# A change to a kernel

A Trainium2 kernel in raw Bass. Each change is traced through the code before it is run; then its result is given, and at the end why.

## The inputs

From the reference program:

~~~python
D_MODEL = 2048
BATCH = 1
SEQ = 256
DEPTH = 1
CHUNK = 64
N_META = 16
ATT_HEADS = 16
ATT_HEAD_DIM = 128
ATT_WIDTH = ATT_HEADS * ATT_HEAD_DIM
CONV_WIDTH = D_MODEL
CONV_GROUPS = 16
CONV_K = 3
Q_BLOCK = 128
EPS = 1e-6
_IN_SIZES = (ATT_WIDTH, ATT_WIDTH, ATT_WIDTH, ATT_HEADS, ATT_WIDTH,
             CONV_WIDTH, CONV_WIDTH, CONV_WIDTH, CONV_WIDTH, D_MODEL, D_MODEL)
N_IN = 4 * ATT_WIDTH + ATT_HEADS + 4 * CONV_WIDTH + 2 * D_MODEL
kernel_name = "fox_shortconv_gated_hybrid_block"
_drawn_inputs = setup_inputs
def setup_inputs(seed: int = 0) -> dict:
    key = jax.random.key(seed)
    ks = jax.random.split(key, 11)
    f32 = jnp.float32
    x = jax.random.normal(ks[0], (BATCH, SEQ, D_MODEL), f32)
    meta_tokens = jax.random.normal(ks[1], (N_META, D_MODEL), f32)
    norm_gain = 1.0 + 0.01 * jax.random.normal(ks[2], (DEPTH, D_MODEL), f32)
    w_in = jax.random.normal(ks[3], (DEPTH, D_MODEL, N_IN), f32) * D_MODEL ** -0.5
    b_f = (jnp.linspace(1.0, 6.0, ATT_HEADS, dtype=f32)[None, :]
           + 0.1 * jax.random.normal(ks[4], (DEPTH, ATT_HEADS), f32))
    conv_w = jax.random.normal(ks[5], (DEPTH, CONV_K, CONV_WIDTH), f32) * CONV_K ** -0.5
    w_att_o = jax.random.normal(ks[6], (DEPTH, ATT_WIDTH, D_MODEL), f32) * ATT_WIDTH ** -0.5
    w_conv_o = jax.random.normal(ks[7], (DEPTH, CONV_WIDTH, D_MODEL), f32) * CONV_WIDTH ** -0.5
    w_out = jax.random.normal(ks[8], (DEPTH, D_MODEL, D_MODEL), f32) * D_MODEL ** -0.5
    final_gain = 1.0 + 0.01 * jax.random.normal(ks[9], (D_MODEL,), f32)
    return {"x": x, "meta_tokens": meta_tokens, "norm_gain": norm_gain, "w_in": w_in,
            "b_f": b_f, "conv_w": conv_w, "w_att_o": w_att_o, "w_conv_o": w_conv_o,
            "w_out": w_out, "final_gain": final_gain}
def setup_inputs(seed=0):
    import zlib
    import numpy as np
    out = dict(_drawn_inputs(seed))
    spreads = {}
    factors = {}
    for name, (base, spread) in spreads.items():
        noise = np.random.default_rng([zlib.crc32(name.encode()), seed]).standard_normal(out[name].shape)
        drawn = base * np.exp(spread * noise) if base else spread * noise
        out[name] = __import__('jax').numpy.asarray(drawn.astype(out[name].dtype))
    for name, factor in factors.items():
        out[name] = (out[name] * factor).astype(out[name].dtype)
    return out
~~~

## The kernel

This version passes the check below. Parts that the changes do not touch are left out, as marked.

~~~python
from contextlib import ExitStack
import concourse.bass as bass
from concourse import mybir
F32 = mybir.dt.float32
F32R = mybir.dt.float32r
ALU = mybir.AluOpType
ACT = mybir.ActivationFunctionType
AX = mybir.AxisListType
P = 128
D = 2048
SEQ = 256
META = 16
TOK = META + SEQ
HEADS = 16
DH = 128
TAPS = 3
EPS = 1e-6
SCALE = DH ** -0.5
NEG = -1e30
KT = D // P
PAIRS = KT // 2
CONV_TOK = SEQ + TAPS - 1
COL_Q, COL_K, COL_V, COL_F = 0, D, 2 * D, 3 * D
COL_Z = COL_F + HEADS
COL_U, COL_GB, COL_GC, COL_ZC = COL_Z + D, COL_Z + 2 * D, COL_Z + 3 * D, COL_Z + 4 * D
COL_MA, COL_MC = COL_Z + 5 * D, COL_Z + 6 * D
UNIT = 1024
RAW, RING, LEAD = 4, 8, 5
UK = 4
PER = KT // UK
N_CONV, N_F, N_MERGE, N_ATT, N_OUT = 4 * PER, 2, 2 * PER, 4 * PER, 2 * KT
U_CONV = 0
U_F = U_CONV + N_CONV * PAIRS
U_MC = U_F + N_F
U_ATT = U_MC + N_MERGE * PAIRS
U_MA = U_ATT + N_ATT * PAIRS
U_OUT = U_MA + N_MERGE * PAIRS
UNITS = U_OUT + N_OUT
OUT_STEP = 8
OUT_K = OUT_STEP // 2
HALF = 512
K0 = META + P
SC = K0 + TOK
OUT_BANK = (4, 0)
A, B, C, E = 0, 2, 4, 6
FREE_A = {"conv": 1, "mc": 1 + PAIRS, "att": 1 + 2 * PAIRS, "ma": 1 + 4 * PAIRS, "out": 1 + 5 * PAIRS}
FREE_B = FREE_A
FREE_C = {"conv": 1, "f": 1 + PAIRS, "att": 2 + PAIRS, "out": 2 + 3 * PAIRS}
FREE_E = {"conv": 1, "att": 1 + PAIRS, "out": 1 + 3 * PAIRS}
def hybrid_block(nc, x, meta_tokens, norm_gain, w_in, b_f, conv_w, w_att_o, w_conv_o, w_out,
                 final_gain, neg_c_dram, out):
    at = {}
    base = (nc.sbuf_base + 31) // 32 * 32
    def region(name, size):
        nonlocal base
        at[name] = base
        base += size
    region("h", 2 * KT * TOK * 4)
    region("o", 2 * KT * SEQ * 4)
    region("p", KT * SEQ * 4)
    region("m", 2 * KT * SEQ * 4)
# ... lines 62 to 65 left out
    def place(reg, name, shape, dtype=F32):
        t = nc.alloc_sbuf_tensor_at(name, shape, dtype, offset=at[reg])
        size = 4
        for s in shape[1:]:
            size *= s
        at[reg] += (size + 31) // 32 * 32
        return t
    misc = lambda name, shape, dtype=F32: place("misc", name, shape, dtype)
    ident = misc("ident", [P, P])
    chan_rows = misc("chan_rows", [(TAPS + 1) * KT, P])
    chan = misc("chan", [P, TAPS + 1, KT])
    bf = misc("bf", [HEADS, 1])
    mask = misc("mask", [P, SC])
    gate = misc("gate", [P, 2, SEQ])
    prod = misc("prod", [P, 2, SEQ])
    prod2 = misc("prod2", [P, 2, SEQ])
    sumsq = misc("sumsq", [P, 4])
    y_sumsq = misc("y_sumsq", [P, 2, 4])
    y_part = misc("y_part", [P, 2, 2])
    var = misc("var", [P, 4])
    minus_half = misc("minus_half", [P, 4])
    rstd = misc("rstd", [P, 4])
# ... lines 88 to 91 left out
    w_raw = place("raw", "w_raw", [P, RAW, UNIT])
    w_hi = place("hi", "w_hi", [P, RING, UNIT], F32R)
    w_lo = place("lo", "w_lo", [P, RING, UNIT], F32R)
    h_at, o_at, m_at = at["h"], at["o"], at["m"]
    x_nat = place("o", "x_nat", [P, 2, D])
    meta_nat = place("o", "meta_nat", [META, D])
    square0 = place("o", "square0", [P, D])
    square1 = place("m", "square1", [P, D])
    p_at = at["p"]
    square_meta = place("p", "square_meta", [META, D])
    at["o"], at["m"], at["p"] = o_at, m_at, p_at
# ... lines 103 to 132 left out
    p_lo = place("m", "p_lo", [P, 2, 3 * P], F32R)
    tail_hi = place("m", "tail_hi", [META, 2, 2 * META], F32R)
    tail_lo = place("m", "tail_lo", [META, 2, 2 * META], F32R)
    assert at["m"] <= m_at + 2 * KT * SEQ * 4
    at["m"] = m_at
    m_hi = place("m", "m_hi", [P, KT, SEQ], F32R)
    m_lo = place("m", "m_lo", [P, KT, SEQ], F32R)
    at["h"], at["o"] = h_at, o_at
    x_res = place("h", "x_res", [P, 2, D])
    gain_b = place("h", "gain_b", [P, D])
    y = place("o", "y", [P, 2, D])
    square2 = place("o", "square2", [P, 2, D])
    y_gain = place("p", "y_gain", [P, 2, D])
    assert at["misc"] <= nc.sbuf_usable_end
    with ExitStack() as ctx:
        ps = ctx.enter_context(nc.psum_tensor("ps", [P, 8, 512], F32))
        sem = lambda name: ctx.enter_context(nc.semaphore(name))
        x_landed = [sem(f"x_landed{t}") for t in range(3)]
        rows_landed = sem("rows_landed")
        bf_landed = sem("bf_landed")
        w_landed = [sem(f"w_landed{s}") for s in range(RAW)]
        w_rounded = sem("w_rounded")
        w_split = sem("w_split")
        w_used = sem("w_used")
        free = {A: sem("free_a"), B: sem("free_b"), C: sem("free_c"), E: sem("free_e")}
        consts = sem("consts")
        ones_made = sem("ones_made")
        ss_act, ss_dve = sem("ss_act"), sem("ss_dve")
        var_done, rstd_done = sem("var_done"), sem("rstd_done")
        normed = [sem(f"normed{t}") for t in range(3)]
        chan_t, chan_done = sem("chan_t"), sem("chan_done")
# ... lines 164 to 172 left out
        merge_step, m_rounded, m_split = sem("merge_step"), sem("m_rounded"), sem("m_split")
        y_ready = sem("y_ready")
        x_res_landed, gain_landed = sem("x_res_landed"), sem("gain_landed")
        y_added, y_ss, y_gained, y_partial, y_var, y_rstd = (
            sem("y_added"), sem("y_ss"), sem("y_gained"), sem("y_partial"), sem("y_var"), sem("y_rstd"))
        y_scaled = [sem("y_scaled_left"), sem("y_scaled_right")]
        stored = sem("stored")
        block = ctx.enter_context(nc.Block())
        CONV_STEPS = 4
        ATT_STEPS = 6
        LEFT, MID, RIGHT = slice(0, UNIT), slice(UNIT, UNIT + HALF), slice(UNIT + HALF, D)
        Y_PIECES = [(0, LEFT, 0), (1, LEFT, 0), (0, MID, 1), (0, RIGHT, 2), (1, MID, 1), (1, RIGHT, 2)]
        Y_READY = (2, 4, 5, 6, 7, 8)
        LEFT_GAINED = (1, 2)
        POOL_UNITS = 4
        def h_bank(k):
            return 2 + k % 6
        def count(i, per, c):
            return c if i is None else i * per + c
        @block.sync
        def _(sp):
            def load(i, per, c, src, k=UK):
                sp.wait_ge(w_split, count(i, per, c + 1))
                dst = w_raw[:, c % RAW, :].rearrange("p (k n) -> p k n", k=k)
                sp.dma_start(dst, src).then_inc(w_landed[c % RAW], 16)
            def load_stage(first, sources):
                per = PER * len(sources)
                with sp.Fori(1, PAIRS + 1) as i:
                    for j in range(per):
                        w_k, col = sources[j // PER]
                        rows = slice(j % PER * UK, j % PER * UK + UK)
                        load(i, per, first + j - per,
                             w_k[:, rows, bass.ds(i * (2 * P) + (col - 2 * P), 2 * P)])
            w_in_k, w_conv_k, w_att_k, w_out_k = (
                w.rearrange("(k p) n -> p k n", p=P) for w in (w_in, w_conv_o, w_att_o, w_out))
            for t in range(2):
                sp.dma_start(x_nat[:, t, :], x[t * P:(t + 1) * P, :]).then_inc(x_landed[t], 16)
            load_stage(U_CONV, [(w_in_k, COL_U), (w_in_k, COL_GC), (w_in_k, COL_GB), (w_in_k, COL_ZC)])
            for j in range(N_F):
                load(None, 0, U_F + j, w_in_k[:, j * 8:j * 8 + 8, COL_F:COL_F + P], k=8)
            load_stage(U_MC, [(w_in_k, COL_MC), (w_conv_k, 0)])
            load_stage(U_ATT, [(w_in_k, COL_K), (w_in_k, COL_Q), (w_in_k, COL_V), (w_in_k, COL_Z)])
            load_stage(U_MA, [(w_in_k, COL_MA), (w_att_k, 0)])
            with sp.Fori(0, N_OUT // OUT_STEP) as i:
                for j in range(OUT_STEP):
                    half = slice(j // OUT_K * UNIT, (j // OUT_K + 1) * UNIT)
                    load(i, OUT_STEP, U_OUT + j, w_out_k[:, bass.ds(i * OUT_K + j % OUT_K, 1), half], k=1)
            sp.wait_ge(w_used, RING + U_OUT)
            sp.dma_start(x_res[:], x.rearrange("(t p) d -> p t d", p=P)).then_inc(x_res_landed, 16)
            sp.dma_start(gain_b[:], final_gain.partition_broadcast(P)).then_inc(gain_landed, 16)
            for t in range(2):
                for c in range(2):
                    sp.wait_ge(y_scaled[c], t + 1)
                    cols = slice(c * UNIT, (c + 1) * UNIT)
                    sp.dma_start(out[t * P:(t + 1) * P, cols], y[:, t, cols]).then_inc(stored, 16)
            sp.wait_ge(stored, 4 * 16)
        @block.gpsimd
        def _(pool):
            nc.gpsimd.memset(ident[:], 1.0).then_inc(ones_made, 1)
            nc.gpsimd.memset(mask[:], 0.0).then_inc(ones_made, 1)
            nc.gpsimd.memset(minus_half[:], -0.5).then_inc(ones_made, 1)
            pool.wait_ge(ones_made, 3)
            nc.gpsimd.affine_select(out=ident[:], in_=ident[:], pattern=[[-1, P]], compare_op=ALU.is_equal,
                                    fill=0.0, base=0, channel_multiplier=1).then_inc(consts, 1)
            nc.gpsimd.affine_select(out=mask[:, 0:K0], in_=mask[:, 0:K0], pattern=[[-1, K0]],
                                    compare_op=ALU.is_ge, fill=NEG, base=META, channel_multiplier=1)
            nc.gpsimd.affine_select(out=mask[:, K0:SC], in_=mask[:, K0:SC], pattern=[[-1, TOK]],
                                    compare_op=ALU.is_ge, fill=NEG, base=K0, channel_multiplier=1
                                    ).then_inc(consts, 1)
            for n, (t, rows) in enumerate(((2, META), (0, P), (1, P))):
                pool.wait_ge(var_done, n + 1)
                nc.gpsimd.tensor_tensor(rstd[0:rows, t:t + 1], var[0:rows, t:t + 1], minus_half[0:rows, t:t + 1],
                                        ALU.pow).then_inc(rstd_done, 1)
                if n == 0:
                    pool.wait_ge(rstd_done, 1)
                    nc.gpsimd.tensor_scalar(meta_nat[:], meta_nat[:], rstd[0:META, 2:3], None, ALU.mult
                                            ).then_inc(normed[2], 1)
            for n in range(POOL_UNITS):
                pool.wait_ge(w_landed[n], 16)
                nc.gpsimd.tensor_copy(w_hi[:, n, :], w_raw[:, n, :]).then_inc(w_rounded, 1)
            pool.wait_ge(consts, 2)
            pool.sem_inc(bias_made, 1)
            with pool.Fori(0, PAIRS) as i:
                pool.wait_ge(bias_landed, i * 16 + 16)
                pool.wait_ge(free[C], i * 2 + FREE_C["att"])
                for b in range(2):
                    nc.gpsimd.tensor_tensor(bias[:, b, 0:K0], mask[:, 0:K0], neg_cb[:, b, 0:K0], ALU.add)
                    last = nc.gpsimd.tensor_tensor(bias[:, b, K0:SC], mask[:, K0:SC], neg_cb[:, b, :], ALU.add)
                last.then_inc(bias_made, 1)
            for t in range(2):
                pool.wait_ge(y_var, t + 1)
                nc.gpsimd.tensor_tensor(rstd[:, t:t + 1], var[:, t:t + 1], minus_half[:, t:t + 1],
                                        ALU.pow).then_inc(y_rstd, 1)
        @block.scalar
        def _(act):
            def round_unit(i, per, c):
                act.wait_ge(w_landed[c % RAW], count(i, per // RAW * 16, c // RAW * 16 + 16))
                act.wait_ge(w_used, count(i, per, c + 1))
                nc.scalar.copy(w_hi[:, c % RING, :], w_raw[:, c % RAW, :]).then_inc(w_rounded, 1)
            act.dma_start(meta_nat[:], meta_tokens).then_inc(x_landed[2], 16)
            act.dma_start(chan_rows[0:TAPS * KT, :], conv_w.rearrange("t (k p) -> (t k) p", p=P)).then_inc(rows_landed, 16)
            act.dma_start(chan_rows[TAPS * KT:(TAPS + 1) * KT, :], norm_gain.rearrange("a (k p) -> (a k) p", p=P)).then_inc(rows_landed, 16)
            act.dma_start(bf[:], b_f.rearrange("a h -> h a")).then_inc(bf_landed, 16)
            act.wait_ge(x_landed[0], 16)
            nc.scalar.activation(square0[:], x_nat[:, 0, :], ACT.Square, accum_out=sumsq[:, 0:1]).then_inc(ss_act, 1)
            act.wait_ge(x_landed[1], 16)
            nc.scalar.activation(square1[:], x_nat[:, 1, :], ACT.Square, accum_out=sumsq[:, 1:2]).then_inc(ss_act, 1)
            act.wait_ge(chan_done, 1)
            for k in range(KT):
                act.wait_ge(h_turned, k + 1)
                nc.scalar.activation(h_hi[:, k, :], ps[:, h_bank(k), 0:TOK], ACT.Copy,
                                     scale=chan[:, TAPS, k:k + 1]).then_inc(h_rounded, 1)
            act.wait_ge(w_rounded, POOL_UNITS)
            for n in range(POOL_UNITS, LEAD + 1):
                round_unit(None, 0, n)
            with act.Fori(0, PAIRS) as i:
                for j in range(1, N_CONV + 1):
                    round_unit(i, N_CONV, U_CONV + j + LEAD)
                    if j == PER:
                        act.wait_ge(w_used, count(i, N_CONV, RING + U_CONV + j))
                        nc.scalar.copy(u_sb[:], ps[:, A:A + 2, 0:CONV_TOK]).then_inc(free[A], 1)
                act.wait_ge(w_used, count(i, N_CONV, RING + U_CONV + N_CONV))
                nc.scalar.activation(gate[:], ps[:, E:E + 2, 0:SEQ], ACT.Sigmoid).then_inc(conv_sig, 1)
                act.wait_ge(conv_step, count(i, CONV_STEPS, 4))
# ... lines 297 to 313 left out
            with act.Fori(0, PAIRS) as i:
                for j in range(1, N_ATT + 1):
# ... lines 316 to 341 left out
                    if j == 15:
                        act.wait_ge(p_turned, count(i, 1, 1))
                        nc.scalar.copy(p_hi[:], ps[:, C:C + 2, 0:3 * P])
                        nc.scalar.copy(tail_hi[:], ps[0:META, C:C + 2, 3 * P:3 * P + 2 * META]
                                       ).then_inc(p_rounded, 1)
                act.wait_ge(w_used, count(i, N_ATT, RING + U_ATT + N_ATT))
                nc.scalar.activation(gate[:], ps[:, B:B + 2, 0:SEQ], ACT.Exp, scale=-1.0).then_inc(z_exp, 1)
                act.wait_ge(free[E], count(i, 2, FREE_E["att"] + 2))
                nc.scalar.copy(o_hi[:, bass.ds(i * 2, 2), :], prod2[:]).then_inc(o_rounded, 1)
            with act.Fori(0, PAIRS) as i:
                for j in range(1, N_MERGE + 1):
                    round_unit(i, N_MERGE, U_MA + j + LEAD)
                    if j == PER:
                        act.wait_ge(w_used, count(i, N_MERGE, RING + U_MA + j))
                        act.wait_ge(free[B], count(i, 1, FREE_B["ma"]))
                        nc.scalar.activation(gate[:], ps[:, A:A + 2, 0:SEQ], ACT.Sigmoid).then_inc(free[A], 1)
                act.wait_ge(merge_step, count(i, 1, 1))
                nc.scalar.copy(m_hi[:, bass.ds(i * 2, 2), :], prod2[:]).then_inc(m_rounded, 1)
            rest = UNITS - (U_OUT + 1 + LEAD)
            with act.Fori(0, rest // RING) as i:
                for j in range(RING):
                    round_unit(i, RING, U_OUT + 1 + LEAD + j)
            for n in range(UNITS - rest % RING, UNITS):
                round_unit(None, 0, n)
            for n, (t, cols, slot) in enumerate(Y_PIECES):
                act.wait_ge(y_added, n + 1)
                nc.scalar.activation(square2[:, t, cols], y[:, t, cols], ACT.Square,
                                     accum_out=y_sumsq[:, t, slot:slot + 1]).then_inc(y_ss, 1)
            for t in range(2):
                act.wait_ge(y_rstd, t + 1)
                act.wait_ge(y_gained, LEFT_GAINED[t])
                nc.scalar.activation(y[:, t, 0:UNIT], y_gain[:, t, 0:UNIT], ACT.Copy, scale=rstd[:, t:t + 1]
                                     ).then_inc(y_scaled[0], 1)
        @block.vector
        def _(dve):
            def split_unit(i, per, c):
                dve.wait_ge(w_rounded, count(i, per, c + 1))
                nc.vector.tensor_tensor(w_lo[:, c % RING, :], w_raw[:, c % RAW, :],
                                        w_hi[:, c % RING, :].bitcast(F32), ALU.subtract).then_inc(w_split, 1)
            dve.sem_inc(w_split, RAW)
            dve.sem_inc(w_used, RING)
            dve.wait_ge(x_landed[2], 16)
            nc.vector.tensor_tensor_reduce(out=square_meta[:], in0=meta_nat[:], in1=meta_nat[:], scale=1.0,
                                           scalar=0.0, op0=ALU.mult, op1=ALU.add,
                                           accum_out=sumsq[0:META, 2:3]).then_inc(ss_dve, 1)
            dve.wait_ge(ss_dve, 1)
            nc.vector.tensor_scalar(var[0:META, 2:3], sumsq[0:META, 2:3], 1.0 / D, EPS, ALU.mult,
                                    ALU.add).then_inc(var_done, 1)
            dve.wait_ge(chan_t, 1)
            nc.vector.tensor_copy(chan[:], ps[:, 0, 0:(TAPS + 1) * KT].rearrange("p (t k) -> p t k", k=KT)
                                  ).then_inc(chan_done, 1)
            for t in range(2):
                dve.wait_ge(ss_act, t + 1)
                nc.vector.tensor_scalar(var[:, t:t + 1], sumsq[:, t:t + 1], 1.0 / D, EPS, ALU.mult,
                                        ALU.add).then_inc(var_done, 1)
                dve.wait_ge(rstd_done, t + 2)
                for c in range(4):
                    cols = slice(c * D // 4, (c + 1) * D // 4)
                    nc.vector.tensor_scalar(x_nat[:, t, cols], x_nat[:, t, cols], rstd[:, t:t + 1], None, ALU.mult
                                            ).then_inc(normed[t], 1)
            dve.wait_ge(chan_done, 1)
            for k in range(KT):
                if k % 4 == 0:
                    split_unit(None, 0, k // 4)
                dve.wait_ge(h_rounded, k + 1)
                nc.vector.scalar_tensor_tensor(out=h_lo[:, k, :], in0=ps[:, h_bank(k), 0:TOK],
                                               scalar=chan[:, TAPS, k:k + 1], in1=h_hi[:, k, :].bitcast(F32),
                                               op0=ALU.mult, op1=ALU.subtract).then_inc(h_split, 1)
            dve.wait_ge(h_split, KT)
            for bank in (A, B, C, E):
# ... lines 412 to 414 left out
            with dve.Fori(0, PAIRS) as i:
                def step(n):
                    dve.wait_ge(conv_step, count(i, CONV_STEPS, n))
                for j in range(1, N_CONV + 1):
                    split_unit(i, N_CONV, U_CONV + j + LEAD)
                    if j == 2 * PER:
                        dve.wait_ge(w_used, count(i, N_CONV, RING + U_CONV + j))
                        dve.wait_ge(free[A], count(i, 1, FREE_A["conv"]))
                        nc.vector.tensor_tensor(cu[:], ps[:, B:B + 2, 0:CONV_TOK], u_sb[:], ALU.mult
# ... lines 424 to 478 left out
                def step(n):
                    dve.wait_ge(att_step, count(i, ATT_STEPS, n))
# ... lines 481 to 540 left out
            with dve.Fori(0, PAIRS) as i:
# ... lines 542 to 551 left out
                nc.vector.tensor_tensor(m_lo[:, bass.ds(i * 2, 2), :], prod2[:],
                                        m_hi[:, bass.ds(i * 2, 2), :].bitcast(F32), ALU.subtract
                                        ).then_inc(m_split, 1)
            rest = UNITS - (U_OUT + 1 + LEAD)
            with dve.Fori(0, rest // RING) as i:
# ... lines 557 to 559 left out
                split_unit(None, 0, n)
            dve.wait_ge(x_res_landed, 16)
            dve.wait_ge(gain_landed, 16)
            def gain(t, cols):
                nc.vector.tensor_tensor(y_gain[:, t, cols], y[:, t, cols], gain_b[:, cols], ALU.mult
                                        ).then_inc(y_gained, 1)
            for n, (t, cols, slot) in enumerate(Y_PIECES):
                dve.wait_ge(y_ready, Y_READY[n])
                bank = OUT_BANK[cols.start // UNIT] + 2 * t + cols.start % UNIT // HALF
                banks = (cols.stop - cols.start) // HALF
                nc.vector.tensor_tensor(y[:, t, cols], ps[:, bank:bank + banks, :], x_res[:, t, cols], ALU.add
                                        ).then_inc(y_added, 1)
                if n == 1:
                    dve.wait_ge(y_added, 2)
                    gain(0, LEFT)
                    gain(1, LEFT)
                    dve.wait_ge(y_ss, 2)
                    nc.vector.tensor_scalar(y_part[:, :, 0], y_sumsq[:, :, 0], 1.0 / D, EPS, ALU.mult, ALU.add
                                            ).then_inc(y_partial, 1)
                    dve.wait_ge(y_partial, 1)
            for t in range(2):
                dve.wait_ge(y_added, 4 + 2 * t)
                if t == 0:
                    dve.wait_ge(y_ss, 3)
                for slot in (1, 2):
                    dve.wait_ge(y_ss, 2 + 2 * t + slot)
                    src, dst = (y_part[:, t, 0:1], y_part[:, t, 1:2]) if slot == 1 else (
                        y_part[:, t, 1:2], var[:, t:t + 1])
                    nc.vector.scalar_tensor_tensor(out=dst, in0=y_sumsq[:, t, slot:slot + 1], scalar=1.0 / D,
                                                   in1=src, op0=ALU.mult, op1=ALU.add
                                                   ).then_inc(y_partial if slot == 1 else y_var, 1)
                    if slot == 1:
                        dve.wait_ge(y_partial, t + 2)
                gain(t, slice(UNIT, D))
            for t in range(2):
                dve.wait_ge(y_rstd, t + 1)
                dve.wait_ge(y_gained, t + 3)
                nc.vector.tensor_scalar(y[:, t, UNIT:D], y_gain[:, t, UNIT:D], rstd[:, t:t + 1], None, ALU.mult
                                        ).then_inc(y_scaled[1], 1)
        @block.tensor
        def _(pe):
            def project(i, per, c, bank, rhs_hi, rhs_lo, part, kt0, blocks=2, k_in=UK,
                        before=None, after=None):
                pe.wait_ge(w_split, count(i, per, RAW + c + 1))
                width = UNIT // k_in
                cols = part.stop - part.start
                for kk in range(k_in):
                    k = kt0 + kk
                    if before:
                        before(k)
                    for b in range(blocks):
                        w = slice(kk * width + b * P, kk * width + (b + 1) * P)
                        dst = ps[:, bank + b, 0:cols]
                        hi, lo = w_hi[:, c % RING, w], w_lo[:, c % RING, w]
                        last = product(dst, hi, lo, rhs_hi[:, k, part], rhs_lo[:, k, part],
                                       start=(k == 0), stop=(k == KT - 1))
                        if kk == k_in - 1 and b == blocks - 1:
                            last.then_inc(w_used, 1)
                    if after:
                        after(k)
            def product(dst, a_hi, a_lo, b_hi, b_lo, start=True, stop=True):
                nc.tensor.matmul(dst, a_hi, b_hi, start=start, stop=False)
                nc.tensor.matmul(dst, a_hi, b_lo, start=False, stop=False)
                return nc.tensor.matmul(dst, a_lo, b_hi, start=False, stop=stop)
            ALL, REAL, CONV = slice(0, TOK), slice(META, TOK), slice(META - TAPS + 1, TOK)
# ... lines 625 to 642 left out
            def conv_pair(i, first):
                for j in range(first, N_CONV):
                    bank = (A, B, C, E)[j // PER]
                    if j % PER == 0:
                        name = {A: FREE_A, B: FREE_B, C: FREE_C, E: FREE_E}[bank]
                        pe.wait_ge(free[bank], count(i, 1, name["conv"]))
                    part = CONV if j < 2 * PER else REAL
                    project(i, N_CONV, U_CONV + j, bank, h_hi, h_lo, part, j % PER * UK)
# ... lines 651 to 653 left out
                def before(k):
                    pe.wait_ge(h_split, k + 1)
                def after(k):
                    if k + 6 < KT:
                        turn(k + 6)
# ... lines 659 to 673 left out
            with pe.Fori(0, PAIRS) as i:
# ... lines 675 to 712 left out
                for b in range(2):
# ... lines 714 to 721 left out
                    last = product(o[:, 2 * P - META:2 * P], v_hi[0:META, b, 2 * P:3 * P],
                                   v_lo[0:META, b, 2 * P:3 * P], tail_hi[:, b, second], tail_lo[:, b, second],
                                   start=False)
                last.then_inc(pv_done, 1)
            with pe.Fori(0, PAIRS) as i:
                for j in range(N_MERGE):
# ... lines 728 to 730 left out
                    if j == PER:
                        pe.wait_ge(o_split, 2 * PAIRS)
                    src_hi, src_lo, part = (h_hi, h_lo, REAL) if j < PER else (o_hi, o_lo, slice(0, SEQ))
                    project(i, N_MERGE, U_MA + j, bank, src_hi, src_lo, part, j % PER * UK)
            for u in range(N_OUT):
                k, c = u // OUT_STEP * OUT_K + u % OUT_K, u // OUT_K % 2
                if k == 0:
                    for bank, name in (((C, FREE_C), (E, FREE_E)), ((A, FREE_A), (B, FREE_B)))[c]:
                        pe.wait_ge(free[bank], name["out"])
                if c == 0 and k % 2 == 0:
                    pe.wait_ge(m_split, k // 2 + 1)
                pe.wait_ge(w_split, RAW + U_OUT + u + 1)
                slot = (U_OUT + u) % RING
                for t in range(2):
                    toks = slice(t * P, (t + 1) * P)
                    for q in range(2):
                        w = slice(q * HALF, (q + 1) * HALF)
                        m, ml, wh, wl = m_hi[:, k, toks], m_lo[:, k, toks], w_hi[:, slot, w], w_lo[:, slot, w]
                        last = product(ps[:, OUT_BANK[c] + 2 * t + q, :], m, ml, wh, wl,
                                       start=(k == 0), stop=(k == KT - 1))
                        if k == KT - 1:
                            last.then_inc(y_ready, 1)
                if k < KT - 1:
                    last.then_inc(w_used, 1)
_INS = ["x", "meta_tokens", "norm_gain", "w_in", "b_f", "conv_w", "w_att_o", "w_conv_o", "w_out", "final_gain"]
def kernel(**inputs):
    import numpy as np
    import concourse.bacc as bacc
    from concourse.bass_utils import run_bass_kernel_spmd
    nc = bacc.Bacc("TRN2", target_bir_lowering=False, num_devices=1)
    arrays, args = {}, []
    for name in _INS:
        a = np.ascontiguousarray(inputs[name])
        if name in ("x", "w_in", "conv_w", "w_att_o", "w_conv_o", "w_out"):
            a = a.reshape(a.shape[1:])
        arrays[f"in_{name}"] = a
        args.append(nc.dram_tensor(f"in_{name}", a.shape, mybir.dt.from_np(a.dtype), kind="ExternalInput").ap())
    neg_c_dram = nc.dram_tensor("neg_c_dram", (HEADS, TOK), F32, kind="Internal").ap()
    out = nc.dram_tensor("out", (SEQ, D), F32, kind="ExternalOutput").ap()
    hybrid_block(nc, *args, neg_c_dram, out)
    r = run_bass_kernel_spmd(nc, [arrays], core_ids=[0])
    return r.results[0]["out"].reshape(1, SEQ, D)
~~~

## The check

Each version is built for the chip and then run in the instruction-level simulator with its race detector on. The run must end, and the outputs must be finite and agree with the reference within bounds. A version can fail by a data race, a semaphore race, a deadlock, NaN or inf, wrong values, a read of memory that it has not written, or a refusal by the build. The simulator fills memory that was never written with NaN and refuses most reads of bytes that still belong to an earlier tile. The race detector takes semaphore waits and drains, with what follows from them, as order. Queue order serves between TensorE's matmuls and transposes, except in the row-tile case below; on another engine it does not order a compute instruction's write after an earlier compute instruction's read, whatever the distance. It also counts as data races, when nothing orders them, two engines on one PSUM bank and 32-partition quadrant, reads included; two matmuls from different row tiles of one tiling mode into one bank and quadrant; and two Pool instructions in which different Q7 cores both read or both write the same 16 partitions, the cores being counted from each operand's start partition. A wait on an engine's compute instruction covers its earlier compute instructions. Most reads of SBUF or PSUM bytes last written under another tensor's name are refused, padding included.

## Change 1, to the kernel above

~~~diff
--- before.py
+++ after.py
@@ -49,12 +49,13 @@
 FREE_E = {"conv": 1, "att": 1 + PAIRS, "out": 1 + 3 * PAIRS}
 def hybrid_block(nc, x, meta_tokens, norm_gain, w_in, b_f, conv_w, w_att_o, w_conv_o, w_out,
                  final_gain, neg_c_dram, out):
-    at = {}
+    at, end = {}, {}
     base = (nc.sbuf_base + 31) // 32 * 32
     def region(name, size):
         nonlocal base
         at[name] = base
         base += size
+        end[name] = base
     region("h", 2 * KT * TOK * 4)
     region("o", 2 * KT * SEQ * 4)
     region("p", KT * SEQ * 4)
@@ -69,6 +70,7 @@
         for s in shape[1:]:
             size *= s
         at[reg] += (size + 31) // 32 * 32
+        assert at[reg] <= end[reg], name
         return t
     misc = lambda name, shape, dtype=F32: place("misc", name, shape, dtype)
     ident = misc("ident", [P, P])
@@ -79,9 +81,12 @@
     gate = misc("gate", [P, 2, SEQ])
     prod = misc("prod", [P, 2, SEQ])
     prod2 = misc("prod2", [P, 2, SEQ])
-    sumsq = misc("sumsq", [P, 4])
-    y_sumsq = misc("y_sumsq", [P, 2, 4])
-    y_part = misc("y_part", [P, 2, 2])
+    sumsq = misc("sumsq", [P, 2, 2])
+    sums = misc("sums", [P, 2])
+    warm_up = misc("warm_up", [P, 4])
+    meta_sumsq = misc("meta_sumsq", [META, 1])
+    y_sumsq = misc("y_sumsq", [P, 8])
+    y_mean = misc("y_mean", [P, 8])
     var = misc("var", [P, 4])
     minus_half = misc("minus_half", [P, 4])
     rstd = misc("rstd", [P, 4])
@@ -95,8 +100,7 @@
     h_at, o_at, m_at = at["h"], at["o"], at["m"]
     x_nat = place("o", "x_nat", [P, 2, D])
     meta_nat = place("o", "meta_nat", [META, D])
-    square0 = place("o", "square0", [P, D])
-    square1 = place("m", "square1", [P, D])
+    square = place("m", "square", [P, 2, D])
     p_at = at["p"]
     square_meta = place("p", "square_meta", [META, D])
     at["o"], at["m"], at["p"] = o_at, m_at, p_at
@@ -133,21 +137,22 @@
     p_lo = place("m", "p_lo", [P, 2, 3 * P], F32R)
     tail_hi = place("m", "tail_hi", [META, 2, 2 * META], F32R)
     tail_lo = place("m", "tail_lo", [META, 2, 2 * META], F32R)
-    assert at["m"] <= m_at + 2 * KT * SEQ * 4
     at["m"] = m_at
     m_hi = place("m", "m_hi", [P, KT, SEQ], F32R)
     m_lo = place("m", "m_lo", [P, KT, SEQ], F32R)
-    at["h"], at["o"] = h_at, o_at
+    at["h"], at["o"], at["p"] = h_at, o_at, p_at
     x_res = place("h", "x_res", [P, 2, D])
     gain_b = place("h", "gain_b", [P, D])
     y = place("o", "y", [P, 2, D])
     square2 = place("o", "square2", [P, 2, D])
     y_gain = place("p", "y_gain", [P, 2, D])
-    assert at["misc"] <= nc.sbuf_usable_end
+    assert base <= nc.sbuf_usable_end
     with ExitStack() as ctx:
         ps = ctx.enter_context(nc.psum_tensor("ps", [P, 8, 512], F32))
         sem = lambda name: ctx.enter_context(nc.semaphore(name))
-        x_landed = [sem(f"x_landed{t}") for t in range(3)]
+        x_landed = [[sem(f"x_landed{t}{c}") for c in range(2)] for t in range(2)]
+        meta_landed = sem("meta_landed")
+        warm = sem("warm")
         rows_landed = sem("rows_landed")
         bf_landed = sem("bf_landed")
         w_landed = [sem(f"w_landed{s}") for s in range(RAW)]
@@ -173,18 +178,17 @@
         merge_step, m_rounded, m_split = sem("merge_step"), sem("m_rounded"), sem("m_split")
         y_ready = sem("y_ready")
         x_res_landed, gain_landed = sem("x_res_landed"), sem("gain_landed")
-        y_added, y_ss, y_gained, y_partial, y_var, y_rstd = (
-            sem("y_added"), sem("y_ss"), sem("y_gained"), sem("y_partial"), sem("y_var"), sem("y_rstd"))
+        y_added, y_ss, y_gained, y_var, y_rstd = (
+            sem("y_added"), sem("y_ss"), sem("y_gained"), sem("y_var"), sem("y_rstd"))
         y_scaled = [sem("y_scaled_left"), sem("y_scaled_right")]
         stored = sem("stored")
         block = ctx.enter_context(nc.Block())
         CONV_STEPS = 4
         ATT_STEPS = 6
-        LEFT, MID, RIGHT = slice(0, UNIT), slice(UNIT, UNIT + HALF), slice(UNIT + HALF, D)
-        Y_PIECES = [(0, LEFT, 0), (1, LEFT, 0), (0, MID, 1), (0, RIGHT, 2), (1, MID, 1), (1, RIGHT, 2)]
-        Y_READY = (2, 4, 5, 6, 7, 8)
-        LEFT_GAINED = (1, 2)
-        POOL_UNITS = 4
+        Y_PIECES = [(0, slice(0, UNIT)), (0, slice(UNIT, D)),
+                    (1, slice(0, UNIT)), (1, slice(UNIT, UNIT + HALF)), (1, slice(UNIT + HALF, D))]
+        Y_READY = (2, 4, 6, 7, 8)
+        Y_LAST = (1, 4)
         def h_bank(k):
             return 2 + k % 6
         def count(i, per, c):
@@ -206,7 +210,14 @@
             w_in_k, w_conv_k, w_att_k, w_out_k = (
                 w.rearrange("(k p) n -> p k n", p=P) for w in (w_in, w_conv_o, w_att_o, w_out))
             for t in range(2):
-                sp.dma_start(x_nat[:, t, :], x[t * P:(t + 1) * P, :]).then_inc(x_landed[t], 16)
+                for c in range(2):
+                    cols = slice(c * D // 2, (c + 1) * D // 2)
+                    sp.dma_start(x_nat[:, t, cols], x[t * P:(t + 1) * P, cols]).then_inc(x_landed[t][c], 16)
+            sp.dma_start(chan_rows[0:TAPS * KT, :], conv_w.rearrange("t (k p) -> (t k) p", p=P)
+                         ).then_inc(rows_landed, 16)
+            sp.dma_start(chan_rows[TAPS * KT:(TAPS + 1) * KT, :], norm_gain.rearrange("a (k p) -> (a k) p", p=P)
+                         ).then_inc(rows_landed, 16)
+            sp.dma_start(bf[:], b_f.rearrange("a h -> h a")).then_inc(bf_landed, 16)
             load_stage(U_CONV, [(w_in_k, COL_U), (w_in_k, COL_GC), (w_in_k, COL_GB), (w_in_k, COL_ZC)])
             for j in range(N_F):
                 load(None, 0, U_F + j, w_in_k[:, j * 8:j * 8 + 8, COL_F:COL_F + P], k=8)
@@ -221,11 +232,11 @@
             sp.dma_start(x_res[:], x.rearrange("(t p) d -> p t d", p=P)).then_inc(x_res_landed, 16)
             sp.dma_start(gain_b[:], final_gain.partition_broadcast(P)).then_inc(gain_landed, 16)
             for t in range(2):
-                for c in range(2):
-                    sp.wait_ge(y_scaled[c], t + 1)
-                    cols = slice(c * UNIT, (c + 1) * UNIT)
+                for side, n, cols in ((0, 2 * t + 1, slice(0, HALF)), (1, t + 1, slice(UNIT, D)),
+                                      (0, 2 * t + 2, slice(HALF, UNIT))):
+                    sp.wait_ge(y_scaled[side], n)
                     sp.dma_start(out[t * P:(t + 1) * P, cols], y[:, t, cols]).then_inc(stored, 16)
-            sp.wait_ge(stored, 4 * 16)
+            sp.wait_ge(stored, 6 * 16)
         @block.gpsimd
         def _(pool):
             nc.gpsimd.memset(ident[:], 1.0).then_inc(ones_made, 1)
@@ -243,13 +254,6 @@
                 pool.wait_ge(var_done, n + 1)
                 nc.gpsimd.tensor_tensor(rstd[0:rows, t:t + 1], var[0:rows, t:t + 1], minus_half[0:rows, t:t + 1],
                                         ALU.pow).then_inc(rstd_done, 1)
-                if n == 0:
-                    pool.wait_ge(rstd_done, 1)
-                    nc.gpsimd.tensor_scalar(meta_nat[:], meta_nat[:], rstd[0:META, 2:3], None, ALU.mult
-                                            ).then_inc(normed[2], 1)
-            for n in range(POOL_UNITS):
-                pool.wait_ge(w_landed[n], 16)
-                nc.gpsimd.tensor_copy(w_hi[:, n, :], w_raw[:, n, :]).then_inc(w_rounded, 1)
             pool.wait_ge(consts, 2)
             pool.sem_inc(bias_made, 1)
             with pool.Fori(0, PAIRS) as i:
@@ -259,9 +263,9 @@
                     nc.gpsimd.tensor_tensor(bias[:, b, 0:K0], mask[:, 0:K0], neg_cb[:, b, 0:K0], ALU.add)
                     last = nc.gpsimd.tensor_tensor(bias[:, b, K0:SC], mask[:, K0:SC], neg_cb[:, b, :], ALU.add)
                 last.then_inc(bias_made, 1)
-            for t in range(2):
-                pool.wait_ge(y_var, t + 1)
-                nc.gpsimd.tensor_tensor(rstd[:, t:t + 1], var[:, t:t + 1], minus_half[:, t:t + 1],
+            for t, n in enumerate(Y_LAST):
+                pool.wait_ge(y_var, n + 1)
+                nc.gpsimd.tensor_tensor(rstd[:, t:t + 1], y_mean[:, n:n + 1], minus_half[:, t:t + 1],
                                         ALU.pow).then_inc(y_rstd, 1)
         @block.scalar
         def _(act):
@@ -269,21 +273,24 @@
                 act.wait_ge(w_landed[c % RAW], count(i, per // RAW * 16, c // RAW * 16 + 16))
                 act.wait_ge(w_used, count(i, per, c + 1))
                 nc.scalar.copy(w_hi[:, c % RING, :], w_raw[:, c % RAW, :]).then_inc(w_rounded, 1)
-            act.dma_start(meta_nat[:], meta_tokens).then_inc(x_landed[2], 16)
-            act.dma_start(chan_rows[0:TAPS * KT, :], conv_w.rearrange("t (k p) -> (t k) p", p=P)).then_inc(rows_landed, 16)
-            act.dma_start(chan_rows[TAPS * KT:(TAPS + 1) * KT, :], norm_gain.rearrange("a (k p) -> (a k) p", p=P)).then_inc(rows_landed, 16)
-            act.dma_start(bf[:], b_f.rearrange("a h -> h a")).then_inc(bf_landed, 16)
-            act.wait_ge(x_landed[0], 16)
-            nc.scalar.activation(square0[:], x_nat[:, 0, :], ACT.Square, accum_out=sumsq[:, 0:1]).then_inc(ss_act, 1)
-            act.wait_ge(x_landed[1], 16)
-            nc.scalar.activation(square1[:], x_nat[:, 1, :], ACT.Square, accum_out=sumsq[:, 1:2]).then_inc(ss_act, 1)
+            act.dma_start(meta_nat[:], meta_tokens).then_inc(meta_landed, 16)
+            act.wait_ge(ones_made, 3)
+            nc.scalar.activation(warm_up[:], minus_half[:], ACT.Square).then_inc(warm, 1)
+            for t in range(2):
+                for c in range(2):
+                    cols = slice(c * D // 2, (c + 1) * D // 2)
+                    act.wait_ge(x_landed[t][c], 16)
+                    nc.scalar.activation(square[:, t, cols], x_nat[:, t, cols], ACT.Square,
+                                         accum_out=sumsq[:, t, c:c + 1]).then_inc(ss_act, 1)
+            round_unit(None, 0, 0)
             act.wait_ge(chan_done, 1)
             for k in range(KT):
                 act.wait_ge(h_turned, k + 1)
                 nc.scalar.activation(h_hi[:, k, :], ps[:, h_bank(k), 0:TOK], ACT.Copy,
                                      scale=chan[:, TAPS, k:k + 1]).then_inc(h_rounded, 1)
-            act.wait_ge(w_rounded, POOL_UNITS)
-            for n in range(POOL_UNITS, LEAD + 1):
+                if k % UK == UK - 1:
+                    round_unit(None, 0, k // UK + 1)
+            for n in range(PER + 1, LEAD + 1):
                 round_unit(None, 0, n)
             with act.Fori(0, PAIRS) as i:
                 for j in range(1, N_CONV + 1):
@@ -363,15 +370,15 @@
                     round_unit(i, RING, U_OUT + 1 + LEAD + j)
             for n in range(UNITS - rest % RING, UNITS):
                 round_unit(None, 0, n)
-            for n, (t, cols, slot) in enumerate(Y_PIECES):
+            for n, (t, cols) in enumerate(Y_PIECES):
                 act.wait_ge(y_added, n + 1)
                 nc.scalar.activation(square2[:, t, cols], y[:, t, cols], ACT.Square,
-                                     accum_out=y_sumsq[:, t, slot:slot + 1]).then_inc(y_ss, 1)
-            for t in range(2):
-                act.wait_ge(y_rstd, t + 1)
-                act.wait_ge(y_gained, LEFT_GAINED[t])
-                nc.scalar.activation(y[:, t, 0:UNIT], y_gain[:, t, 0:UNIT], ACT.Copy, scale=rstd[:, t:t + 1]
-                                     ).then_inc(y_scaled[0], 1)
+                                     accum_out=y_sumsq[:, n:n + 1]).then_inc(y_ss, 1)
+                if n in Y_LAST:
+                    act.wait_ge(y_rstd, t + 1)
+                    for cols in (slice(0, HALF), slice(HALF, UNIT)):
+                        nc.scalar.activation(y[:, t, cols], y_gain[:, t, cols], ACT.Copy, scale=rstd[:, t:t + 1]
+                                             ).then_inc(y_scaled[0], 1)
         @block.vector
         def _(dve):
             def split_unit(i, per, c):
@@ -380,25 +387,32 @@
                                         w_hi[:, c % RING, :].bitcast(F32), ALU.subtract).then_inc(w_split, 1)
             dve.sem_inc(w_split, RAW)
             dve.sem_inc(w_used, RING)
-            dve.wait_ge(x_landed[2], 16)
+            dve.wait_ge(meta_landed, 16)
             nc.vector.tensor_tensor_reduce(out=square_meta[:], in0=meta_nat[:], in1=meta_nat[:], scale=1.0,
                                            scalar=0.0, op0=ALU.mult, op1=ALU.add,
-                                           accum_out=sumsq[0:META, 2:3]).then_inc(ss_dve, 1)
+                                           accum_out=meta_sumsq[:]).then_inc(ss_dve, 1)
             dve.wait_ge(ss_dve, 1)
-            nc.vector.tensor_scalar(var[0:META, 2:3], sumsq[0:META, 2:3], 1.0 / D, EPS, ALU.mult,
+            nc.vector.tensor_scalar(var[0:META, 2:3], meta_sumsq[:], 1.0 / D, EPS, ALU.mult,
                                     ALU.add).then_inc(var_done, 1)
-            dve.wait_ge(chan_t, 1)
-            nc.vector.tensor_copy(chan[:], ps[:, 0, 0:(TAPS + 1) * KT].rearrange("p (t k) -> p t k", k=KT)
-                                  ).then_inc(chan_done, 1)
+            dve.wait_ge(rstd_done, 1)
+            nc.vector.tensor_scalar(meta_nat[:], meta_nat[:], rstd[0:META, 2:3], None, ALU.mult
+                                    ).then_inc(normed[2], 1)
             for t in range(2):
-                dve.wait_ge(ss_act, t + 1)
-                nc.vector.tensor_scalar(var[:, t:t + 1], sumsq[:, t:t + 1], 1.0 / D, EPS, ALU.mult,
+                dve.wait_ge(ss_act, 2 * t + 2)
+                nc.vector.tensor_tensor(sums[:, t:t + 1], sumsq[:, t, 0:1], sumsq[:, t, 1:2], ALU.add
+                                        ).then_inc(ss_dve, 1)
+                dve.wait_ge(ss_dve, t + 2)
+                nc.vector.tensor_scalar(var[:, t:t + 1], sums[:, t:t + 1], 1.0 / D, EPS, ALU.mult,
                                         ALU.add).then_inc(var_done, 1)
                 dve.wait_ge(rstd_done, t + 2)
                 for c in range(4):
                     cols = slice(c * D // 4, (c + 1) * D // 4)
                     nc.vector.tensor_scalar(x_nat[:, t, cols], x_nat[:, t, cols], rstd[:, t:t + 1], None, ALU.mult
                                             ).then_inc(normed[t], 1)
+                if t == 0:
+                    dve.wait_ge(chan_t, 1)
+                    nc.vector.tensor_copy(chan[:], ps[:, 0, 0:(TAPS + 1) * KT].rearrange("p (t k) -> p t k", k=KT)
+                                          ).then_inc(chan_done, 1)
             dve.wait_ge(chan_done, 1)
             for k in range(KT):
                 if k % 4 == 0:
@@ -560,42 +574,30 @@
                 split_unit(None, 0, n)
             dve.wait_ge(x_res_landed, 16)
             dve.wait_ge(gain_landed, 16)
-            def gain(t, cols):
-                nc.vector.tensor_tensor(y_gain[:, t, cols], y[:, t, cols], gain_b[:, cols], ALU.mult
-                                        ).then_inc(y_gained, 1)
-            for n, (t, cols, slot) in enumerate(Y_PIECES):
+            for n, (t, cols) in enumerate(Y_PIECES):
                 dve.wait_ge(y_ready, Y_READY[n])
                 bank = OUT_BANK[cols.start // UNIT] + 2 * t + cols.start % UNIT // HALF
                 banks = (cols.stop - cols.start) // HALF
                 nc.vector.tensor_tensor(y[:, t, cols], ps[:, bank:bank + banks, :], x_res[:, t, cols], ALU.add
                                         ).then_inc(y_added, 1)
-                if n == 1:
-                    dve.wait_ge(y_added, 2)
-                    gain(0, LEFT)
-                    gain(1, LEFT)
-                    dve.wait_ge(y_ss, 2)
-                    nc.vector.tensor_scalar(y_part[:, :, 0], y_sumsq[:, :, 0], 1.0 / D, EPS, ALU.mult, ALU.add
-                                            ).then_inc(y_partial, 1)
-                    dve.wait_ge(y_partial, 1)
-            for t in range(2):
-                dve.wait_ge(y_added, 4 + 2 * t)
-                if t == 0:
-                    dve.wait_ge(y_ss, 3)
-                for slot in (1, 2):
-                    dve.wait_ge(y_ss, 2 + 2 * t + slot)
-                    src, dst = (y_part[:, t, 0:1], y_part[:, t, 1:2]) if slot == 1 else (
-                        y_part[:, t, 1:2], var[:, t:t + 1])
-                    nc.vector.scalar_tensor_tensor(out=dst, in0=y_sumsq[:, t, slot:slot + 1], scalar=1.0 / D,
-                                                   in1=src, op0=ALU.mult, op1=ALU.add
-                                                   ).then_inc(y_partial if slot == 1 else y_var, 1)
-                    if slot == 1:
-                        dve.wait_ge(y_partial, t + 2)
-                gain(t, slice(UNIT, D))
-            for t in range(2):
-                dve.wait_ge(y_rstd, t + 1)
-                dve.wait_ge(y_gained, t + 3)
-                nc.vector.tensor_scalar(y[:, t, UNIT:D], y_gain[:, t, UNIT:D], rstd[:, t:t + 1], None, ALU.mult
-                                        ).then_inc(y_scaled[1], 1)
+                dve.wait_ge(y_added, n + 1)
+                nc.vector.tensor_tensor(y_gain[:, t, cols], y[:, t, cols], gain_b[:, cols], ALU.mult
+                                        ).then_inc(y_gained, 1)
+                dve.wait_ge(y_ss, n + 1)
+                if n == 0 or n - 1 in Y_LAST:
+                    last = nc.vector.tensor_scalar(y_mean[:, n:n + 1], y_sumsq[:, n:n + 1], 1.0 / D, EPS,
+                                                   ALU.mult, ALU.add)
+                else:
+                    dve.wait_ge(y_var, n)
+                    last = nc.vector.scalar_tensor_tensor(out=y_mean[:, n:n + 1], in0=y_sumsq[:, n:n + 1],
+                                                          scalar=1.0 / D, in1=y_mean[:, n - 1:n],
+                                                          op0=ALU.mult, op1=ALU.add)
+                last.then_inc(y_var, 1)
+                if n in Y_LAST:
+                    dve.wait_ge(y_gained, n + 1)
+                    dve.wait_ge(y_rstd, t + 1)
+                    nc.vector.tensor_scalar(y[:, t, UNIT:D], y_gain[:, t, UNIT:D], rstd[:, t:t + 1], None, ALU.mult
+                                            ).then_inc(y_scaled[1], 1)
         @block.tensor
         def _(pe):
             def project(i, per, c, bank, rhs_hi, rhs_lo, part, kt0, blocks=2, k_in=UK,
@@ -732,7 +734,15 @@
                         pe.wait_ge(o_split, 2 * PAIRS)
                     src_hi, src_lo, part = (h_hi, h_lo, REAL) if j < PER else (o_hi, o_lo, slice(0, SEQ))
                     project(i, N_MERGE, U_MA + j, bank, src_hi, src_lo, part, j % PER * UK)
-            for u in range(N_OUT):
+            def out_product(u, t, q):
+                k, c = u // OUT_STEP * OUT_K + u % OUT_K, u // OUT_K % 2
+                toks, w, slot = slice(t * P, (t + 1) * P), slice(q * HALF, (q + 1) * HALF), (U_OUT + u) % RING
+                last = product(ps[:, OUT_BANK[c] + 2 * t + q, :], m_hi[:, k, toks], m_lo[:, k, toks],
+                               w_hi[:, slot, w], w_lo[:, slot, w], start=(k == 0), stop=(k == KT - 1))
+                if k == KT - 1:
+                    last.then_inc(y_ready, 1)
+                return last
+            for u in range(N_OUT - RING):
                 k, c = u // OUT_STEP * OUT_K + u % OUT_K, u // OUT_K % 2
                 if k == 0:
                     for bank, name in (((C, FREE_C), (E, FREE_E)), ((A, FREE_A), (B, FREE_B)))[c]:
@@ -740,18 +750,22 @@
                 if c == 0 and k % 2 == 0:
                     pe.wait_ge(m_split, k // 2 + 1)
                 pe.wait_ge(w_split, RAW + U_OUT + u + 1)
-                slot = (U_OUT + u) % RING
                 for t in range(2):
-                    toks = slice(t * P, (t + 1) * P)
                     for q in range(2):
-                        w = slice(q * HALF, (q + 1) * HALF)
-                        m, ml, wh, wl = m_hi[:, k, toks], m_lo[:, k, toks], w_hi[:, slot, w], w_lo[:, slot, w]
-                        last = product(ps[:, OUT_BANK[c] + 2 * t + q, :], m, ml, wh, wl,
-                                       start=(k == 0), stop=(k == KT - 1))
-                        if k == KT - 1:
-                            last.then_inc(y_ready, 1)
-                if k < KT - 1:
-                    last.then_inc(w_used, 1)
+                        last = out_product(u, t, q)
+                last.then_inc(w_used, 1)
+            last_units = list(range(N_OUT - RING, N_OUT))
+            pe.wait_ge(m_split, PAIRS)
+            for u in last_units:
+                pe.wait_ge(w_split, RAW + U_OUT + u + 1)
+                for q in range(2):
+                    out_product(u, 0, q)
+            for u in last_units[:OUT_K]:
+                for q in range(2):
+                    out_product(u, 1, q)
+            for q in range(2):
+                for u in last_units[OUT_K:]:
+                    out_product(u, 1, q)
 _INS = ["x", "meta_tokens", "norm_gain", "w_in", "b_f", "conv_w", "w_att_o", "w_conv_o", "w_out", "final_gain"]
 def kernel(**inputs):
     import numpy as np
~~~

### Trace

1. The diff in order.
 - `region`/`place`: an `end` table and a per-region assert.
 - misc tiles: `sumsq` becomes [P,2,2]; `sums`, `warm_up`, `meta_sumsq`, `y_mean` are new; `y_sumsq` becomes [P,8].
 - `square` [P,2,D] in m replaces `square0` and `square1`; `at["p"]` is reset before `y_gain`; the last assert tests `base`.
 - Semaphores: `x_landed` 2x2, `meta_landed`, `warm`; `y_partial` goes. `Y_PIECES` has 5 entries; `Y_READY` and `Y_LAST` are set; `POOL_UNITS` goes.
 - SP: x in halves, row and `bf` loads moved here, six stores.
 - Pool: meta scaling and four roundings removed; final rstd read from `y_mean`.
 - ACT: warm-up, four squares, rounding of units 0..5, a new tail.
 - DVE: meta scaling, `sums`, later `chan` copy, a new tail.
 - PE: the last eight output units are reordered by t.

2. Space. Is any printed placement past its region's end? In o, `x_nat` 16384 + `meta_nat` 8192 = 24576 of 32768. `square` is 16384 of m's 32768. `square_meta` is 8192 of p's 16384. `y` + `square2` = 32768 of 32768. `y_gain` is 16384 of 16384 from `p_at`. `x_res` + `gain_b` = 24576 of h's 34816. Misc grows by 96 bytes. The sizes of the raw, hi, lo and misc regions are on left-out lines; if misc were declared smaller than its tiles the new assert would fire, but no printed line shows that.

3. First sums. ACT waits `ones_made` 3 before reading `minus_half`, so the warm-up reads written bytes. Each square waits its own `x_landed[t][c]` at 16 and bumps `ss_act`: 1, 2, 3, 4. DVE waits 2t+2 = 2, then 4, before reading both columns of `sumsq[:, t]`. `ss_dve` goes 1 (meta), 2, 3, and the waits are 1, 2, 3. `var_done` goes 1, 2, 3 in Pool's order meta, 0, 1. No read precedes its writer.

4. Does DVE overwrite `x_nat` or `meta_nat` while something reads it? `x_nat[:, t]` is rewritten only after `ss_act` 2t+2, when both ACT reads are done. `meta_nat` is scaled after `wait_ge(ss_dve, 1)`, which covers DVE's own read, and after `rstd_done` 1. `normed[2]` still gets 1 and `normed[t]` still gets 4.

5. `square` now covers 16 KiB of m. Could a later tenant of m write before the squares end? DVE has passed `ss_act` 4 before any later work, and Pool passes `var_done` 3, which follows that. ACT's later work waits `h_turned`, which needs normalised tokens through the partly hidden `turn`. Ordered for DVE and Pool by printed lines.

6. `chan` copy moved behind t = 0 scaling. Does `chan_t` need something DVE does later? In the earlier code DVE waited `chan_t` before any x scaling, so PE's transpose cannot depend on it. The row loads on SP precede the weight loads. PE reaches bank 0 for conv only after `before(k)` sees `h_split`, which follows `chan_done`. No cycle and no bank clash.

7. Weight rounding. ACT rounds unit 0, then units 1, 2, 3, 4 at k = 3, 7, 11, 15, then `range(5, 6)`, unit 5. DVE splits unit k//4 at k = 0, 4, 8, 12. At k = 4 it needs `w_rounded` 2, given after ACT's k = 3, whose `h_rounded` DVE has consumed. Does ACT at k = 15 wait for ever on `w_landed[0]` 32? SP loads unit 4 once `w_split` is 5 = RAW + 1, reached at DVE's k = 0. Unit 5 needs 6, reached at k = 4. `w_used` waits of 1..6 are below the preset 8. Removing Pool's copies leaves ACT as the single source of `w_rounded`.

8. Output units. N_OUT = 32, RING = 8, so the loop runs u = 0..23 and bumps `w_used` 24 times. ACT's last unit needs `w_used` = UNITS = U_OUT + 32; the total is 8 + U_OUT + 24, the same number. The remaining units 24..31 need no slot to be released. For u = 24..27, c = 0 and k = 12..15; for u = 28..31, c = 1 and k = 12..15. All eight slots stay resident through both t passes, and each is waited by `w_split` in the t = 0 pass. `m_split` at PAIRS covers k = 15. Every bank still receives k in ascending order, starting in the first loop, where the `free` waits remain.

9. `y_ready`: t = 0, u = 27 gives 1, 2 (banks 4, 5); u = 31 gives 3, 4 (banks 0, 1). Then t = 1, u = 27 gives 5, 6 (banks 6, 7); last, q = 0 gives 7 (bank 2) and q = 1 gives 8 (bank 3). `Y_READY` (2, 4, 6, 7, 8) with the bank formula gives banks 4-5, 0-1, 6-7, 2, 3. Can DVE meet PE in one bank? At 7 it reads bank 2 while PE writes bank 3. The Trainium skill's PSUM page forbids two engines on one bank and quadrant at once and says PSUM writes land in issue order; here the banks are disjoint.

10. Tail on DVE. n = 0 writes `y_mean` 0 with EPS; n = 1 waits `y_var` 1 and adds column 0. n = 2 restarts since 1 is in `Y_LAST`; n = 3 and n = 4 wait 3 and 4. Pool waits `y_var` 2 and 5 and reads columns 1 and 4, the complete means of t = 0 and 1. Each `y_sumsq` column is read after `y_ss` n+1.

11. The wait of ACT on `y_gained` is gone. Is its read of `y_gain[:, t, 0:UNIT]` unordered? `y_rstd` t+1 follows Pool's wait on `y_var`, whose DVE instruction comes after the gains of that t; a wait on a compute instruction covers the engine's earlier compute instructions. ACT also overwrites `y` left, read earlier by its own square: DVE waits `y_ss` n+1 before that `y_var`, so the read is finished along the same chain. DVE's overwrite of `y` right waits `y_gained` n+1 and has waited `y_ss` n+1. Closed on both engines.

12. Could the tail stall? After n = 1, ACT and DVE both wait for `y_rstd` 1; Pool needs only `y_var` 2, already given. PE does not wait on the tail. `y_scaled[0]` rises 1..4, and SP waits 1, 2, 3, 4 for the matching column halves; `y_scaled[1]` waits are 1 and 2. Six stores give 96, as waited.

13. Operands: the new additions and scalings are SBUF-only on DVE, the pow is SBUF-only on Pool, and the column slices match in shape. `y_mean` and `sums` are written under their own names before being read.

14. Weighing: the riskiest access is ACT's scaled write over `y` without `y_gained`; `act.wait_ge(y_rstd, t + 1)` closes it through `y_var` and `y_ss`. The residual doubt is the per-region assert against unprinted region sizes. The forecast is a pass.

Verdict before the run: it passes the check (chance of passing: 86 in 100).

### Result

The version passed the check.

## Why change 1 passed

A near version failed with a data race:

~~~text
RaceCondition: Single-core race (core 0)
WRITE(y_gain_116) without proper synchronization with prior op READ(m_hi_110) which is PE instruction #10103, but this WRITE is only synchronized with PE instructions through #10101.
Prior Instruction I-4240 :  PE Matmult out=[dt.float32@ps_set+1536:[[4096, 128], [1, 512]]] in=[dt.float32r@w_lo_72_set+6656:[[8192, 128], [1, 512]], dt.float32r@m_hi_110_set+3200:[[4096, 128], [1, 128]]] start_tensor_calc=False stop_tensor_calc=False tile_size=(128, 128) tile_position=(0, 0) 
[cut]
~~~

From that version to this one:

~~~diff
--- before.py
+++ after.py
@@ -50,5 +50,5 @@
 def hybrid_block(nc, x, meta_tokens, norm_gain, w_in, b_f, conv_w, w_att_o, w_conv_o, w_out,
                  final_gain, neg_c_dram, out):
-    at = {}
+    at, end = {}, {}
     base = (nc.sbuf_base + 31) // 32 * 32
     def region(name, size):
@@ -56,4 +56,5 @@
         at[name] = base
         base += size
+        end[name] = base
     region("h", 2 * KT * TOK * 4)
     region("o", 2 * KT * SEQ * 4)
@@ -70,4 +71,5 @@
             size *= s
         at[reg] += (size + 31) // 32 * 32
+        assert at[reg] <= end[reg], name
         return t
     misc = lambda name, shape, dtype=F32: place("misc", name, shape, dtype)
@@ -136,9 +138,8 @@
     tail_hi = place("m", "tail_hi", [META, 2, 2 * META], F32R)
     tail_lo = place("m", "tail_lo", [META, 2, 2 * META], F32R)
-    assert at["m"] <= m_at + 2 * KT * SEQ * 4
     at["m"] = m_at
     m_hi = place("m", "m_hi", [P, KT, SEQ], F32R)
     m_lo = place("m", "m_lo", [P, KT, SEQ], F32R)
-    at["h"], at["o"] = h_at, o_at
+    at["h"], at["o"], at["p"] = h_at, o_at, p_at
     x_res = place("h", "x_res", [P, 2, D])
     gain_b = place("h", "gain_b", [P, D])
@@ -146,5 +147,5 @@
     square2 = place("o", "square2", [P, 2, D])
     y_gain = place("p", "y_gain", [P, 2, D])
-    assert at["misc"] <= nc.sbuf_usable_end
+    assert base <= nc.sbuf_usable_end
     with ExitStack() as ctx:
         ps = ctx.enter_context(nc.psum_tensor("ps", [P, 8, 512], F32))
~~~

The place most likely to break is where `y_gain` lies. At 2·2048·4 = 16384 bytes per partition it fills p exactly, and m, with `m_hi` at its start, follows p. The line that keeps it inside is `at["h"], at["o"], at["p"] = h_at, o_at, p_at`, and `assert at[reg] <= end[reg], name` now tests it.

The near version had neither. Its `y_gain` began behind earlier tenants of p, whose placements are not printed, and reached `m_hi`. The message's read at `m_hi` +3200 is k = 12, t = 1 (12·256 + 128). Output +1536 is bank 3, so this is the q = 1 pass of u = 28, the second matmul of its `product`. The write is likely piece n = 3: it waits only for `y_ready` 7, the end of the q = 0 pass, #10101, while the q = 1 pass still reads `m_hi`. If p was full, that piece covers bytes 12288 to 14336 of m, and the read starts at 12800.

The deciding rule comes from the message: a write needs synchronization with the earlier read on another engine.

The kernel before the change lacked the reset too. If its `y_gain` lay there, the part over k = 12 to 15 was `gain(1, slice(UNIT, D))`, behind `dve.wait_ge(y_added, 4 + 2 * t)` at 6, hence `y_ready` 8, after PE's last read.

The trace in hindsight. The forecast was right. Step 2 decided it by "`y_gain` is 16384 of 16384 from `p_at`", which is what keeps `y_gain` off `m_hi`. It counted the bytes but never asked what lay beyond p, and step 14 named ACT's write over `y` as the riskiest access instead; that chain through `y_var` and `y_ss` does hold. Step 5 rested partly on left-out lines of `turn` and step 6 on the left-out PE lines that give `chan_t`, and step 2 left the raw, hi, lo and misc sizes open. The pass settles these: no region assert fired and no race was reported. What a chip does is not run.

To carry over. When a change makes a consumer start while another engine is still reading, check which bytes each late tile shares with that engine's operands, including where its region cursor stood when the tile was placed.
